# A change to a kernel

A Trainium2 kernel in Tile. Each change is traced through the code before it is run; then its result is given, and at the end why.

## The inputs

From the reference program:

~~~python
D_MODEL = 1024
BATCH = 1
SEQ = 512
DEPTH = 2
N_MIXERS = 2
EPS = 1e-6
LRU_WIDTH = 1280
LRU_BLOCKS = 10
LRU_BLOCK_W = LRU_WIDTH // LRU_BLOCKS
LRU_CONV = 4
LRU_C = 8.0
N_HEADS = 16
HEAD_DIM = 64
N_KV = 4
GROUP = N_HEADS // N_KV
N_BRANCH = 3
CMP_BLOCK = 32
CMP_STRIDE = 16
CMP_HIDDEN = 256
SEL_BLOCK = 64
N_SELECT = 8
WINDOW = 512
Q_BLOCK = 64
FORCED_BONUS = 1e4
NEG = -1e30
Q_COLS = N_HEADS * HEAD_DIM
KV_COLS = 2 * N_KV * HEAD_DIM
NSA_IN = Q_COLS + N_BRANCH * KV_COLS + N_BRANCH * N_HEADS
D_FF = 3072
FFN_CONV = 3
kernel_name = "hybrid_rglru_nsa_convffn"
_drawn_inputs = setup_inputs
def setup_inputs(seed: int = 0) -> dict:
    key = jax.random.key(seed)
    ks = iter(jax.random.split(key, 32))
    n_a = len(range(0, DEPTH, N_MIXERS))
    n_b = len(range(1, DEPTH, N_MIXERS))
    def nrm(shape, scale):
        return jax.random.normal(next(ks), shape, jnp.float32) * scale
    def gain(shape):
        return 1.0 + nrm(shape, 0.05)
    x = nrm((BATCH, SEQ, D_MODEL), 1.0)
    lru_norm_g = gain((n_a, D_MODEL))
    lru_w_in = nrm((n_a, D_MODEL, 2 * LRU_WIDTH), D_MODEL ** -0.5)
    lru_conv_w = nrm((n_a, LRU_CONV, LRU_WIDTH), LRU_CONV ** -0.5)
    lru_conv_b = nrm((n_a, LRU_WIDTH), 0.02)
    lru_gate_w = nrm((n_a, 2, LRU_BLOCKS, LRU_BLOCK_W, LRU_BLOCK_W), LRU_BLOCK_W ** -0.5)
    lru_gate_b = nrm((n_a, 2, LRU_WIDTH), 0.1)
    a_c = jax.random.uniform(next(ks), (n_a, LRU_WIDTH), jnp.float32, 0.9, 0.999)
    s = a_c ** (1.0 / LRU_C)
    lru_a_param = jnp.log(s) - jnp.log1p(-s)
    lru_w_out = nrm((n_a, LRU_WIDTH, D_MODEL), LRU_WIDTH ** -0.5)
    nsa_norm_g = gain((n_b, D_MODEL))
    nsa_w_in = nrm((n_b, D_MODEL, NSA_IN), D_MODEL ** -0.5)
    nsa_cmp_pos = nrm((n_b, 2, CMP_BLOCK, HEAD_DIM), 0.1)
    nsa_cmp_w1 = nrm((n_b, 2, CMP_BLOCK * HEAD_DIM, CMP_HIDDEN), (CMP_BLOCK * HEAD_DIM) ** -0.5)
    nsa_cmp_b1 = nrm((n_b, 2, CMP_HIDDEN), 0.02)
    nsa_cmp_w2 = nrm((n_b, 2, CMP_HIDDEN, HEAD_DIM), CMP_HIDDEN ** -0.5)
    nsa_w_out = nrm((n_b, Q_COLS, D_MODEL), Q_COLS ** -0.5)
    ffn_norm_g = gain((DEPTH, D_MODEL))
    ffn_w_in = nrm((DEPTH, D_MODEL, 2 * D_FF), D_MODEL ** -0.5)
    ffn_conv_w = nrm((DEPTH, FFN_CONV, D_FF), FFN_CONV ** -0.5)
    ffn_conv_b = nrm((DEPTH, D_FF), 0.02)
    ffn_w_out = nrm((DEPTH, D_FF, D_MODEL), D_FF ** -0.5)
    final_norm_g = gain((D_MODEL,))
    return {"x": x, "lru_norm_g": lru_norm_g, "lru_w_in": lru_w_in, "lru_conv_w": lru_conv_w,
            "lru_conv_b": lru_conv_b, "lru_gate_w": lru_gate_w, "lru_gate_b": lru_gate_b,
            "lru_a_param": lru_a_param, "lru_w_out": lru_w_out, "nsa_norm_g": nsa_norm_g,
            "nsa_w_in": nsa_w_in, "nsa_cmp_pos": nsa_cmp_pos, "nsa_cmp_w1": nsa_cmp_w1,
            "nsa_cmp_b1": nsa_cmp_b1, "nsa_cmp_w2": nsa_cmp_w2, "nsa_w_out": nsa_w_out,
            "ffn_norm_g": ffn_norm_g, "ffn_w_in": ffn_w_in, "ffn_conv_w": ffn_conv_w,
            "ffn_conv_b": ffn_conv_b, "ffn_w_out": ffn_w_out, "final_norm_g": final_norm_g}
def setup_inputs(seed=0):
    import zlib
    import numpy as np
    out = dict(_drawn_inputs(seed))
    spreads = {}
    factors = {'lru_gate_b': 3.014, 'nsa_norm_g': 2.73, 'nsa_cmp_b1': 8.0, 'ffn_conv_b': 3.863}
    for name, (base, spread) in spreads.items():
        noise = np.random.default_rng([zlib.crc32(name.encode()), seed]).standard_normal(out[name].shape)
        drawn = base * np.exp(spread * noise) if base else spread * noise
        out[name] = __import__('jax').numpy.asarray(drawn.astype(out[name].dtype))
    for name, factor in factors.items():
        out[name] = (out[name] * factor).astype(out[name].dtype)
    return out
~~~

## The kernel

This version passes the check below. Parts that the changes do not touch are left out, as marked.

~~~python
from contextlib import ExitStack
import numpy as np
import concourse.bass as bass
import concourse.bacc as bacc
import concourse.tile as tile
from concourse import mybir
from concourse.bass_utils import run_bass_kernel_spmd
F32 = mybir.dt.float32
F32R = mybir.dt.float32r
AF = mybir.ActivationFunctionType
ALU = mybir.AluOpType
AX = mybir.AxisListType
NEG = -1e30
NT = 512
KD = 8
NB = 10
NF = 24
DMA = 3
SSQ = (1, 1, 1, 1)
GB = 2
# ... lines 21 to 30 left out
LAT_V = (0.8, 1.6, 2.5)
# ... lines 32 to 35 left out
EVAC = 0.72
# ... lines 37 to 62 left out
P_FW, P_FB = 120, 264
P_B1, P_POS = 312, 316
P_END = 380
C_ID, C_D, C_DC, C_SC, C_ROW, C_ONE, C_SL = 0, 128, 640, 768, 776, 777, 778
C_END = 794
def constants():
    c = np.zeros((128, C_END), np.float32)
    p = np.arange(128)[:, None]
    c[:, C_ID:C_ID + 128] = np.eye(128)
    d = np.arange(512)[None] - 384 - p
    c[:, C_D:C_D + 512] = np.where(d <= 0, d, NEG)
    for i in range(4):
        t = 128 * i + p
        j = np.arange(32)[None]
        dd = np.where((16 * j + 31 <= t) & (j < 31), 16 * j + 15.5 - t, NEG)
# ... lines 78 to 81 left out
    c[:, C_ROW] = np.arange(128) >= 31
    c[:, C_ONE] = 1.0
    c[:, C_SL:C_SL + 16] = SLOPE
    return c
class Trunk:
    def __init__(self, ctx, tc, a, stages):
        self.ctx, self.tc, self.a, self.stages = ctx, tc, a, stages
        self.nc = tc.nc
        nc = self.nc
        self.T, self.V, self.S, self.G = nc.tensor, nc.vector, nc.scalar, nc.gpsimd
        ep = lambda **k: ctx.enter_context(tc.tile_pool(**k))
        self.cp = ep(name="cp", bufs=1)
        self.wp = ep(name="wp", bufs=2)
        self.np_ = ep(name="np", bufs=2)
        self.pp = ep(name="pp", bufs=1, space=bass.MemoryType.PSUM)
    def ring(self, *banks):
        banks = list(banks)
        def new():
            banks.append(banks.pop(0))
            return self.pp.tile([128, NT], F32, name=f"bank{banks[-1]}")
# ... lines 102 to 108 stand in the diff
                w.append((a["lru_in"][NB + n], 1024, True))
# ... lines 110 to 130 stand in the diff
            return self.wx.tile([128, 1024], dt, name=name + "x")
        return self.wp.tile([128, 1024], dt, name=name)
    def _dma(self, i):
        src, n, sp = self.ws[i]
        raw = self.wtile(i, F32, "wraw")
        self.wraw[i] = raw
        if i > 0:
            self.nc.sync.dma_start(raw[:, :n], src)
    def _split(self, i):
        src, n, sp = self.ws[i]
        raw = self.wraw.pop(i)
        hi = self.wtile(i, F32R, "whi")
        lo = self.wtile(i, F32R, "wlo")
        for c in ([slice(0, n // 2), slice(n // 2, n)] if i == 0 else [slice(0, n)]):
            self.S.activation(hi[:, c], raw[:, c], AF.Copy)
            (self.G.tensor_sub if self.manual and WLO else self.V.tensor_sub)(lo[:, c], raw[:, c], hi[:, c].bitcast(F32))
        self.wt[i] = (hi, lo)
    def w(self):
        i = self.wi
        self.wi += 1
        if self.manual:
            return self.wt.pop(i)
        while self.wd < min(i + DMA, len(self.ws)):
            self._dma(self.wd)
            self.wd += 1
        while self.wsp < min(i + 1 + self.spl, len(self.ws)):
            with self.tc.high_priority(offset=HP):
                self._split(self.wsp)
            self.wsp += 1
        return self.wt.pop(i)
    def ahead(self):
        if self.wsp < len(self.ws):
            self._split(self.wsp)
            self.wsp += 1
            if self.wd < min(self.wsp + 1, len(self.ws)):
                self._dma(self.wd)
                self.wd += 1
    def mm3(self, ps, wh, wl, xh, xl, first, last):
        mm = self.T.matmul
        mm(ps, wh, xh, start=first, stop=False)
        mm(ps, wh, xl, start=False, stop=False)
        mm(ps, wl, xh, start=False, stop=last)
    def proj(self, ps, w, xs, ks, nk=KD, M=128, off=0):
        hi, lo = w
        for j, k in enumerate(ks):
            xh, xl = xs[k]
            sl = slice(j * M, (j + 1) * M)
            self.mm3(ps, hi[:, sl], lo[:, sl], xh, xl, k == 0, k == nk - 1)
    def tact(self, out, in_, func, **k):
        ins = self.S.activation(out, in_, func, **k)
        ins = getattr(ins, "ins", ins)
        grp = {AF.Tanh: AF.Sigmoid}.get(func, func)
        if grp == self.tgrp:
            deps = [] if self.manual else self.tins[:1]
        else:
            deps, self.tins, self.tgrp = self.tins, [], grp
        for d in deps:
            self.tc.add_manual_dep(ins, d, mybir.DependencyInfo(
                mybir.DependencyClass.NoSync, mybir.DependencyReason.DATA), reason="table order")
        self.tins.append(ins.name)
    def norm_begin(self, gcol):
        self.gcol = gcol
        self.ssum = self.np_.tile([128, NT], F32, name="ssum", bufs=1)
        self.xs = [None] * KD
# ... lines 195 to 198 left out
    def norm_split(self, k):
        x = self.x[k]
        g = self.prm[:, self.gcol + k:self.gcol + k + 1]
        xh = self.cp.tile([128, NT], F32R, name=f"xh{k}")
        xl = self.cp.tile([128, NT], F32R, name=f"xl{k}")
        self.S.activation(xh, x, AF.Copy, scale=g)
        self.V.scalar_tensor_tensor(xl, x, g, xh.bitcast(F32), op0=ALU.mult, op1=ALU.subtract)
        self.xs[k] = (xh, xl)
    def norm_sq(self, k, first):
# ... lines 208 to 210 left out
        else:
            sq = self.np_.tile([128, NT], F32, name="sq")
            self.S.activation(sq, x, AF.Square)
            self.sq_eng.tensor_add(self.ssum, self.ssum, sq)
    def norm_finish(self, newps):
        T, V = self.T, self.V
        ps = newps()
        parts = [self.ssum] + ([self.ssum2] if self.ssum2 is not None else [])
        self.ssum2 = None
        for t in range(4):
            for j, s in enumerate(parts):
                T.matmul(ps[:, t:t + 1], s[:, 128 * t:128 * t + 128], self.cst[:, C_ONE:C_ONE + 1],
                         start=(j == 0), stop=(j == len(parts) - 1))
        v = self.np_.tile([128, 4], F32, name="nv", bufs=1)
        V.tensor_scalar(v, ps[:, :4], 1.0 / 1024.0, 1e-6, op0=ALU.mult, op1=ALU.add)
        self.rtok = self.np_.tile([128, 4], F32, name="rtok", bufs=1)
        self.G.tensor_tensor(self.rtok, v, self.mhalf, op=ALU.pow)
    def norm_spread(self, newps):
        T = self.T
        ps = newps()
        for t in range(4):
            T.matmul(ps[:, 128 * t:128 * t + 128], self.rtok[:, t:t + 1].to_broadcast([128, 128]),
                     self.ident, start=True, stop=True)
        self.rbc = self.np_.tile([128, NT], F32, name="rbc", bufs=1)
        self.S.activation(self.rbc, ps, AF.Copy)
    def start(self):
        nc, a = self.nc, self.a
        self.prm = self.cp.tile([128, P_END], F32, name="prm")
# ... lines 239 to 241 left out
        self.tins, self.tgrp, self.manual = [], None, False
# ... lines 243 to 247 left out
        src, n, _ = self.ws[0]
# ... lines 249 to 251 left out
        for k in range(KD):
            nc.sync.dma_start(self.x[k], a["x"][k])
            if k == 1:
                nc.sync.dma_start(self.wraw[0][:, h1], src[:, h1])
            if k == 4:
                self._dma(1)
                self.wd = 2
        nc.scalar.dma_start(self.cst, a["cst"])
        nc.scalar.dma_start(self.prm[:, P_CW:], a["prm"][:, P_CW:])
        self.ident = self.cst[:, C_ID:C_ID + 128]
    def warm_up(self, n):
        z = self.np_.tile([128, NT], F32R, name="ssum", bufs=1)
        self.V.memset(z.bitcast(F32), 0.0)
        ps = self.ring(7)()
        for _ in range(n):
            self.T.matmul(ps, z[:, :128], z, start=True, stop=True)
    def run(self):
        wx = ExitStack()
        extra = lambda: wx.enter_context(self.tc.tile_pool(name="wx", bufs=1))
        self.wx = extra()
        self.warm_up(WARM)
        self.start()
        st = self.stages
        g0 = {"lru": P_LRUG, "ffn0": P_FFNG, "nsa": P_NSAG, "ffn1": P_FFNG + 8}
        seq = [s for s in ("lru", "ffn0", "nsa", "ffn1") if s in st]
        self.norm_begin(g0[seq[0]])
        self.sq_eng = self.V
        self.ssum2 = self.np_.tile([128, NT], F32, name="rbc", bufs=1)
        for k in range(KD):
            self.norm_split(k)
            if k < KG:
                sq = self.ssum2 if k == 0 else self.np_.tile([128, NT], F32, name="sq")
                self.G.tensor_mul(sq, self.x[k], self.x[k])
                if k > 0:
                    self.G.tensor_add(self.ssum2, self.ssum2, sq)
            else:
                self.norm_sq(k, k == KG)
            if k in (0, 4):
                self._split(self.wsp)
# ... lines 291 to 312 stand in the diff
            if m == 0:
                self.norm_begin(self.next_g)
            self.norm_add(m, self.next_split)
    def final(self, ts, newps, sq=None):
        T, V, prm = self.T, self.V, self.prm
        n = (ts.stop - ts.start) // 128
        parts = [self.ssum[:, ts]] + ([sq] if sq is not None else [])
        ps = newps()
        for t in range(n):
            for j, p in enumerate(parts):
                T.matmul(ps[:, t:t + 1], p[:, 128 * t:128 * t + 128], self.cst[:, C_ONE:C_ONE + 1],
                         start=(j == 0), stop=(j == len(parts) - 1))
        v = self.np_.tile([128, 4], F32, name="fv")
        V.tensor_scalar(v[:, :n], ps[:, :n], 1.0 / 1024.0, 1e-6, op0=ALU.mult, op1=ALU.add)
        rt = self.np_.tile([128, 4], F32, name="frt")
        self.G.tensor_tensor(rt[:, :n], v[:, :n], self.mhalf[:, :n], op=ALU.pow)
        yield
        ps = newps()
        for t in range(n):
            T.matmul(ps[:, 128 * t:128 * t + 128], rt[:, t:t + 1].to_broadcast([128, 128]),
                     self.ident, start=True, stop=True)
        for k in range(KD):
            x = self.x[k][:, ts]
            if "raw" not in self.stages:
                V.scalar_tensor_tensor(x, x, prm[:, P_FING + k:P_FING + k + 1], ps[:, :128 * n],
                                       op0=ALU.mult, op1=ALU.mult)
            (self.nc.scalar if k % 2 else self.nc.sync).dma_start(self.a["out"][k][:, ts], x)
    def lru(self):
        S, V, G, T, prm = self.S, self.V, self.G, self.T, self.prm
        with ExitStack() as s:
            hp = s.enter_context(self.tc.tile_pool(name="lru_h", bufs=1))
            p = s.enter_context(self.tc.tile_pool(name="lru_t", bufs=2))
            newacc, newg = self.ring(*range(6)), self.ring(6, 7)
            col = lambda c: prm[:, c:c + 1]
            py, px, pg = {}, {}, {}
            y, xc, xcs, r, ig, u, sq = {}, {}, {}, {}, {}, {}, {}
            hy = {}
            def project(d, n):
                d[n] = newacc()
# ... lines 352 to 355 left out
            def conv(n):
                xr = p.tile([128, NT], F32, name="xr")
                V.tensor_mul(xr, px[n], self.rbc)
                xc[n] = p.tile([128, NT], F32, name="xc", bufs=3)
                S.activation(xc[n], xr, AF.Identity, scale=col(P_CW + 30 + n), bias=col(P_CB + n))
                for k in (2, 1, 0):
                    d = 3 - k
                    V.scalar_tensor_tensor(xc[n][:, d:], xr[:, :NT - d], col(P_CW + 10 * k + n),
                                           xc[n][:, d:], op0=ALU.mult, op1=ALU.add)
                ch = p.tile([128, NT], F32R, name="ch")
                cl = p.tile([128, NT], F32R, name="cl")
                S.activation(ch, xc[n], AF.Copy)
                V.tensor_sub(cl, xc[n], ch.bitcast(F32))
                xcs[n] = (ch, cl)
            gw = {}
            def gate_w(n):
                raw = p.tile([128, 256], F32, name="graw", bufs=GB)
                self.nc.sync.dma_start(raw, self.a["lru_gate"][n])
                hi = p.tile([128, 256], F32R, name="ghi", bufs=GB)
                lo = p.tile([128, 256], F32R, name="glo", bufs=GB)
# ... lines 376 to 378 left out
            def gate_mm(n):
                hi, lo = gw.pop(n)
# ... lines 381 to 383 left out
                for j in range(2):
                    ps = newg()
                    sl = slice(128 * j, 128 * j + 128)
# ... lines 387 to 399 left out
            def sqrts(ns):
                for n in ns:
                    sq[n] = p.tile([128, NT], F32, name="sqr", bufs=5)
# ... lines 403 to 414 left out
            def back3(n):
                hh = hp.tile([128, NT], F32R, name=f"hh{n}")
                hl = hp.tile([128, NT], F32R, name=f"hl{n}")
# ... lines 418 to 421 left out
            late = []
            def at(d, *fs):
                while len(late) <= d:
                    late.append([])
                late[d] += fs
# ... lines 427 to 438 left out
            last = {g[-1]: g for g in groups}
# ... lines 440 to 460 left out
            def outp(ps, w, ks, off=0):
                hi, lo = w
                for j, k in enumerate(ks):
                    sl = slice(off + j * 128, off + j * 128 + 128)
# ... lines 465 to 467 left out
            if NB - 2 in last:
                burst(last[NB - 2])
            while late:
# ... lines 471 to 473 left out
            burst(last[NB - 1])
            while late:
                tick()
            po = {}
            for h, ms in enumerate((range(DEF), range(DEF, KD))):
                for m in ms:
                    po[m] = newacc()
                    outp(po[m], self.w(), range(KA))
                w = self.w()
                for j in range(4):
                    m = 4 * h + j
                    outp(po[m], w, range(KA, NB), 128 * (NB - KA) * j)
                    self.resid(m, po[m])
    def softplus(self, hp):
        V, S = self.V, self.S
        t = lambda nm: hp.tile([128, NB], F32, name="sp_" + nm)
        z, nz, mx, ab, ex = t("z"), t("nz"), t("mx"), t("ab"), t("ex")
        V.tensor_scalar(z, self.prm[:, P_AP:P_AP + NB], -1.0, None, op0=ALU.mult)
        V.tensor_scalar(mx, z, 0.0, None, op0=ALU.max)
        V.scalar_tensor_tensor(ab, z, -1.0, z, op0=ALU.mult, op1=ALU.max)
        self.tact(ex, ab, AF.Exp, scale=-1.0)
        d, q, q2, po = t("d"), t("q"), t("q2"), t("po")
        V.tensor_scalar(d, ex, 2.0, None, op0=ALU.add)
        V.reciprocal(d, d)
        V.tensor_mul(q, ex, d)
        V.tensor_mul(q2, q, q)
        V.tensor_scalar(po, q2, 2.0 / 17.0, 2.0 / 15.0, op0=ALU.mult, op1=ALU.add)
        for k in (13, 11, 9, 7, 5, 3, 1):
            V.tensor_mul(po, po, q2)
            V.tensor_scalar(po, po, 2.0 / k, None, op0=ALU.add)
        V.tensor_mul(po, po, q)
        V.tensor_add(po, po, mx)
        sp = hp.tile([128, 2, NB], F32, name="sp")
# ... lines 507 to 567 stand in the diff
        a = self.a
        i = lambda m: (a["nsa_in"][m], 1024, True)
        w = [i(m) for m in (8, 9, 10, 11)]
        w += [(a["nsa_v"][c], 1024, True) for c in range(4)]
        w += [(a["nsa_g"], 384, True)]
        w += [i(m) for m in (12, 14, 0, 1)]
        w += [i(x if k == 'q' else 13 + 2 * x[0]) for k, x, *_ in FILL if k in 'qk']
        w += [(a["nsa_out"][h, m], 1024, True) for h in range(2) for m in range(KD // 2)]
        return w
    def nsa(self):
        S, V, G, T, prm, cst = self.S, self.V, self.G, self.T, self.prm, self.cst
        tc, a = self.tc, self.a
        with ExitStack() as s:
            kp = s.enter_context(tc.tile_pool(name="nsa_k", bufs=1))
            qp = s.enter_context(tc.tile_pool(name="nsa_q", bufs=4))
            K2h = [kp.tile([128, 2, NT], F32R, name=f"K2h{g}") for g in range(4)]
            K2l = [kp.tile([128, 2, NT], F32R, name=f"K2l{g}") for g in range(4)]
            V2 = kp.tile([128, 4, 2, 4, 128], F32R, name="V2")
# ... lines 586 to 589 left out
            def project():
                ps = newacc()
                self.proj(ps, self.w(), self.xs, range(KD))
                return ps
            def q_parts(m, ps, e="V"):
                st = {}
                sub = V.tensor_sub if e == "V" else self.G.tensor_sub
                def qn():
                    st["qn"] = qp.tile([128, NT], F32, name="qn", bufs=1)
                    V.scalar_tensor_tensor(st["qn"], ps(), cst[:, C_SC + m:C_SC + m + 1], self.rbc,
                                           op0=ALU.mult, op1=ALU.mult)
                def ahi():
                    qa = Q[2 * m] = qp.tile([128, NT], F32R, name="qa")
                    S.activation(qa[:64], st["qn"][:64], AF.Copy)
                def bhi():
                    qb = Q[2 * m + 1] = qp.tile([128, NT], F32R, name="qb")
                    S.activation(qb[64:], st["qn"][64:], AF.Copy)
# ... lines 607 to 613 left out
            def k_parts(br, j, ps, e="V"):
                st = {}
                sub = V.tensor_sub if e == "V" else self.G.tensor_sub
# ... lines 617 to 619 left out
                def hi(gg, o):
                    S.activation(K2h[2 * j + gg][64 * o:64 * o + 64, br], st["kn"][64 * gg:64 * gg + 64], AF.Copy)
                def lo(gg, o):
# ... lines 623 to 639 left out
            cp = cs.enter_context(tc.tile_pool(name="nsa_c", bufs=1))
            newT, newS, newO, afill = (self.ring(*b) for b in ((4, 5, 6), (2, 3), (0, 1), (7,)))
            newacc = self.ring(4, 5, 6, 7)
            Gt = [cp.tile([128, 16, 4, 31], F32, name=f"G{kv}") for kv in range(2)]
            first = [project()]
# ... lines 645 to 647 left out
            for kv in range(2):
                for j in range(2):
                    ps = first[j] if kv == 0 else project()
                    t0 = cp.tile([128, NT], F32, name="t0", bufs=2)
                    V.tensor_mul(t0, ps, self.rbc)
                    tv = t0.rearrange("p (c l) -> p l c", l=16)
                    for gg in range(2):
                        b = 64 * gg
                        for par in range(2):
                            ob = 64 * par
                            for hf in range(2):
                                src = tv[b:b + 64, par::2, hf:hf + 31]
                                pc = P_POS + 32 * kv + 16 * par + 8 * hf
                                pos = prm[b:b + 64, pc:pc + 8].unsqueeze(2).to_broadcast([64, 8, 31])
                                eng = V if hf == 0 else G
# ... lines 663 to 665 left out
            def load_w1(n):
                w1.append(cp.tile([128, 1024], F32, name="w1", bufs=4))
# ... lines 668 to 673 left out
            for c in range(4):
                hi, lo = self.w()
                for kk in range(2):
                    k = 2 * c + kk
                    xh, xl = self.xs[k]
                    sl = slice(512 * kk, 512 * kk + 512)
                    for t in range(4):
                        ts = slice(128 * t, 128 * t + 128)
# ... lines 682 to 746 left out
            ap_ = s.enter_context(tc.tile_pool(name="nsa_a", bufs=2))
            newP = lambda dt: ap_.tile([128, NT], dt, name="P", bufs=NP)
            oT = {}
            todo = []
            def at(step, eng, f):
                todo.append((step, "SVGT".index(eng), len(todo), f))
            def perform():
                for step, eng, n, f in sorted(todo):
                    f()
                todo.clear()
# ... lines 757 to 775 left out
                    st["X"] = ap_.tile([128, NT], F32, name="X", bufs=1)
                    dt = cst[:, C_DC:C_DC + 128].rearrange("p (i c) -> p i c", c=32)
                    V.tensor_add(v4(st["X"]), v4(st["pc"]), dt.unsqueeze(2).to_broadcast([128, 4, 4, 32]))
# ... lines 779 to 782 left out
                    V.tensor_sub(v3(st["X"]), v3(st["X"]), st["mx"].unsqueeze(2).to_broadcast([128, 16, 32]))
# ... lines 784 to 786 left out
                        self.G.tensor_mul(v4(st["X"])[:, i], v4(st["X"])[:, i], sl)
# ... lines 788 to 794 left out
                    self.G.tensor_mul(v3(st["X"]), v3(st["X"]), sm.to_broadcast([128, 16, 32]))
# ... lines 796 to 853 left out
                            V.tensor_tensor_reduce(pt[:, sl], st["sp", b][:, sl],
                                                   cst[:, C_D + 384 - 128 * i:C_D + 512], -SLOPE[4 * g + r],
                                                   3e38, ALU.add, ALU.min, accum_out=st["nm"][:, br, r:r + 1])
# ... lines 857 to 931 left out
                    (V if OLO == "V" else G).tensor_sub(ol[:, :, qs], st["o"], oh[:, :, qs].bitcast(F32))
# ... lines 933 to 936 left out
            def proj_in(kind, x):
                def run(t0, t1):
                    st = {}
                    steps = [t0 + GAP + (t1 - t0 - 2 * GAP) * k / (KD - 1) for k in range(KD)]
                    def ch(k):
                        if k == 0:
                            st["ps"], st["w"] = afill(), self.w()
                        if k == 2:
                            self.ahead()
                        hi, lo = st["w"]
                        sl = slice(128 * k, 128 * k + 128)
                        self.mm3(st["ps"], hi[:, sl], lo[:, sl], *self.xs[k], k == 0, k == KD - 1)
                    for k in range(KD):
                        at(steps[k], "T", lambda k=k: ch(k))
                    s1 = steps[-1] + EVAC
                    if kind == "q":
                        parts = q_parts(x, lambda: st["ps"], QLO)
                    else:
                        parts = k_parts(*x, lambda: st["ps"], KLO)
                    for d, e, f in parts:
                        at(s1 + d, e, f)
                return run
            wout = {}
            def proj_out(hf, m, newps):
                def run(t0, t1):
                    st = {}
                    steps = [t0 + GAP + (t1 - t0 - 2 * GAP) * k / 3 for k in range(4)]
                    def ch(j):
                        if j == 0:
                            st["ps"] = newps()
                            if m % 2 == 0:
                                wout[hf] = self.w()
                        if j == 1 and self.manual and m % 2 == 0:
                            self.ahead()
                        hi, lo = wout[hf]
                        sl = slice(512 * (m % 2) + 128 * j, 512 * (m % 2) + 128 * j + 128)
                        oh, ol = oT[2 * hf + j // 2]
                        self.mm3(st["ps"], hi[:, sl], lo[:, sl], oh[:, j % 2], ol[:, j % 2], j == 0, j == 3)
                    for j in range(4):
                        at(steps[j], "T", lambda j=j: ch(j))
                    at(steps[-1] + EVAC, "V", lambda: self.resid(m, st["ps"], last=(hf == 1)))
# ... lines 978 to 984 left out
            for (g, i, brs, w, n), (s0, sn) in zip(win, slots):
# ... lines 986 to 989 left out
                ts = [w + n * j / len(kts) for j in range(len(kts))]
# ... lines 991 to 993 left out
            for kind, x, t0, t1 in FILL:
                if kind == "c":
                    compressed(x, t0, gs[x] + CMP)
                elif kind == "o":
                    proj_out(0, x, afill)(t0, t1)
                else:
                    proj_in(kind, x)(t0, t1)
            compressed(0, CMP0, gs[0] + CMP)
            with tc.manual_schedule():
                self.manual = True
                perform()
            self.manual = False
            for m in range(KD):
                proj_out(1, m, newT)(0, 4)
                perform()
def body(tc, a, stages=("lru", "ffn0", "nsa", "ffn1")):
    with ExitStack() as ctx:
        Trunk(ctx, tc, a, stages).run()
def pack(inputs):
    f = {k: np.asarray(v) for k, v in inputs.items()}
    kt = lambda w, m: w.reshape(-1, 128, m, 128).transpose(2, 1, 0, 3)
    c = np.ascontiguousarray
    col = lambda v: v.reshape(-1, 128).T
    d = {}
    d["x"] = c(f["x"][0].T.reshape(8, 128, 512))
    prm = [col(f["lru_norm_g"][0]), col(f["nsa_norm_g"][0]), col(f["ffn_norm_g"][0]),
           col(f["ffn_norm_g"][1]), col(f["final_norm_g"])]
    prm += [col(f["lru_conv_w"][0, k]) for k in range(4)]
    prm += [col(f["lru_conv_b"][0])]
    prm += [col(f["lru_gate_b"][0, j]) for j in range(2)]
    prm += [col(f["lru_a_param"][0])]
    prm += [col(f["ffn_conv_w"][l, k]) for l in range(2) for k in range(3)]
    prm += [col(f["ffn_conv_b"][l]) for l in range(2)]
    prm += [col(f["nsa_cmp_b1"][0, j]) for j in range(2)]
    for kv in range(2):
        for par in range(2):
            q = f["nsa_cmp_pos"][0, kv, par::2].T
            prm.append(np.concatenate([q, q], 0))
    d["prm"] = c(np.concatenate(prm, 1))
    d["cst"] = constants()
    d["lru_in"] = c(kt(f["lru_w_in"][0], 20)).reshape(20, 128, 1024)
    d["lru_gate"] = c(f["lru_gate_w"][0].transpose(1, 2, 0, 3)).reshape(10, 128, 256)
# ... lines 1036 to 1044 stand in the diff
    d["nsa_in"] = c(kt(np.concatenate(wq, 1), 16)).reshape(16, 128, 1024)
    wv = np.concatenate([w[:, 1792:2048], w[:, 2304:2560]], 1)
    d["nsa_v"] = c(wv.reshape(4, 2, 128, 512).transpose(0, 2, 1, 3)).reshape(4, 128, 1024)
    d["nsa_g"] = c(w[:, 2560:].reshape(8, 128, 48).transpose(1, 0, 2)).reshape(128, 384)
    w1 = f["nsa_cmp_w1"][0].reshape(2, 4, 4, 128, 256)
    d["cmp_w1"] = c(w1.transpose(0, 1, 3, 2, 4)).reshape(2, 4, 128, 1024)
    w2 = f["nsa_cmp_w2"][0].reshape(2, 2, 128, 64)
    w2 = np.concatenate([w2, w2], 3)
    d["cmp_w2"] = c(w2.transpose(2, 0, 1, 3)).reshape(128, 512)
    wo = f["nsa_w_out"][0].reshape(2, 4, 128, 8, 128)
    wo = wo.transpose(0, 3, 2, 1, 4).reshape(2, 4, 2, 128, 512)
    d["nsa_out"] = c(wo.transpose(0, 1, 3, 2, 4)).reshape(2, 4, 128, 1024)
    return d
def kernel(**inputs):
    nc = bacc.Bacc("TRN2", target_bir_lowering=False, num_devices=1)
    arrays, a = {}, {}
    for name, v in pack(inputs).items():
# ... lines 1062 to 1069 left out
    return np.ascontiguousarray(o.reshape(1024, 512).T)[None]
~~~

## The check

Each version is built for the chip and then run in the instruction-level simulator with its race detector on. The run must end, and the outputs must be finite and agree with the reference within bounds. A version can fail by a data race, a semaphore race, a deadlock, NaN or inf, wrong values, a read of memory that it has not written, or a refusal by the build. The simulator fills memory that was never written with NaN and refuses most reads of bytes that still belong to an earlier tile. Tile gives a tile its slot at its first write; tiles of one tag take their slots in the order in which the code first writes them, while other ready work may be reordered; a deadlock over slots is found when the kernel is built.

## Change 1, to the kernel above

~~~diff
--- before.py
+++ after.py
@@ -102,7 +102,6 @@
         return new
     def plan(self):
         a, w = self.a, []
-        nsa = (0, 0)
         if "lru" in self.stages:
             for n in range(NB):
                 w.append((a["lru_in"][n], 1024, True))
@@ -110,21 +109,16 @@
             oa = [(a["lru_oa"][m], 128 * KA, True) for m in range(KD)]
             ob = [(a["lru_ob"][h], 512 * (NB - KA), True) for h in range(2)]
             w += oa[:DEF] + ob[:1] + oa[DEF:] + ob[1:]
+        nx = len(w)
         for l in range(2):
             if l == 1 and "nsa" in self.stages:
-                n0 = len(w)
                 w += self.nsa_plan()
-                nsa = (n0, len(w) + DMA)
             if f"ffn{l}" in self.stages:
-                for f in range(NF):
-                    w.append((a["ffn_in"][l, f], 1024, True))
-                    w.append((a["ffn_in"][l, NF + f], 1024, True))
-                for m in range(KD):
-                    for c in range(3):
-                        w.append((a["ffn_out"][l, m, c], 1024, True))
+                for q in range(NF):
+                    w.append((a["ffn_out"][l, q], 1024, True))
         self.ws, self.wi, self.wd, self.wsp = w, 0, 0, 0
         self.wraw, self.wt = {}, {}
-        self.wx_in = lambda i: not nsa[0] <= i < nsa[1]
+        self.wx_in = lambda i: i < nx
         self.spl = 2
     def wtile(self, i, dt, name):
         if i % 3 == RX and self.wx_in(i):
@@ -291,22 +285,20 @@
                 self.wsp += 1
         for s, nx in zip(seq, seq[1:] + [None]):
             self.next_g = g0[nx] if nx else P_FING
-            self.next_split = nx is not None
+            self.next_split = nx is not None and nx[:3] != "ffn"
+            self.last = nx is None
             self.sq_eng = self.G if SSQ[seq.index(s)] else self.V
             if s == "lru":
                 self.lru()
-            elif s == "nsa":
                 wx.close()
                 self.spl = 1
+            elif s == "nsa":
                 self.nsa()
-                self.wx = extra()
-                self.spl = 2
             else:
                 self.ffn(int(s[-1]))
-        if self.next_split or seq[-1][:3] != "ffn":
+        if seq[-1][:3] != "ffn":
             for _ in self.final(slice(0, NT), self.ring(0, 1)):
                 pass
-        wx.close()
     def resid(self, m, ps, last=True):
         self.V.tensor_add(self.x[m], ps, self.x[m])
         if last:
@@ -507,61 +499,272 @@
         V.tensor_scalar(sp[:, 0], po, 4.0, None, op0=ALU.mult)
         V.tensor_scalar(sp[:, 1], po, -8.0, None, op0=ALU.mult)
         return sp
+    def ffn_x(self, j, sp, hp):
+        S, V = self.S, self.V
+        g = lambda k: self.prm[:, self.gcol + k:self.gcol + k + 1]
+        raw = [sp.tile([128, 1024], F32, name="sg" + e) for e in "st"]
+        blk = lambda i: raw[i // 4][:, 256 * (i % 4):256 * (i % 4) + 256]
+        b11, d1, d2, b21, t3, b22, t4, b12 = (blk(i) for i in range(8))
+        lo, hi = slice(0, 256), slice(256, 512)
+        for b, k, ts in ((b12, 0, hi), (b11, 0, lo), (b22, 1, hi), (b21, 1, lo)):
+            S.activation(b, self.x[2 * j + k][:, ts], AF.Copy, scale=g(2 * j + k))
+        V.tensor_sub(d1, b11, b12)
+        V.scalar_tensor_tensor(d2, b22, -1.0, d1, op0=ALU.mult, op1=ALU.subtract)
+        V.tensor_sub(t3, b22, b12)
+        V.scalar_tensor_tensor(t4, d2, -1.0, b21, op0=ALU.mult, op1=ALU.subtract)
+        his, los = [], []
+        for n, (c0, c1) in enumerate(((0, 512), (512, 1024), (1024, 1792))):
+            if n < 2:
+                hi = self.cp.tile([128, NT], F32R, name=f"xh{2 * j + n}")
+                lo = self.cp.tile([128, NT], F32R, name=f"xl{2 * j + n}")
+            else:
+                hi = hp.tile([128, 768], F32R, name=f"xth{j}")
+                lo = hp.tile([128, 768], F32R, name=f"xtl{j}")
+            src = raw[c0 // 1024][:, c0 % 1024:c0 % 1024 + c1 - c0]
+            S.activation(hi, src, AF.Copy)
+            V.tensor_sub(lo, src, hi.bitcast(F32))
+            for c in range(0, c1 - c0, 256):
+                his.append(hi[:, c:c + 256])
+                los.append(lo[:, c:c + 256])
+        return his, los
     def ffn(self, l):
-        S, V, prm = self.S, self.V, self.prm
+        S, V, G, T, prm, tc = self.S, self.V, self.G, self.T, self.prm, self.tc
         col = lambda c: prm[:, c:c + 1]
         with ExitStack() as s:
-            hp = s.enter_context(self.tc.tile_pool(name=f"ffn_h{l}", bufs=1))
-            p = s.enter_context(self.tc.tile_pool(name=f"ffn_t{l}", bufs=2))
-            newacc = self.ring(*range(8))
-            h = []
+            pool = lambda n, b: s.enter_context(tc.tile_pool(name=f"{n}{l}", bufs=b, reuse_waits="tile"))
+            hp = pool("ffn_h", 1)
+            p = pool("ffn_t", 2)
+            ep = pool("ffn_e", 1)
+            xp = pool("ffn_x", 1)
+            ip = pool("ffn_w", 2)
+            sp = pool("ffn_s", 1)
+            newR, newW, newO = self.ring(0, 1), self.ring(2, 3), self.ring(4, 5, 6, 7)
+            raws, sums, wts = {}, {}, {}
+            def w_dma(f):
+                raws[f] = ip.tile([128, 2048], F32, name="wa")
+                self.nc.sync.dma_start(raws[f], self.a["ffn_in"][l, f])
+                wts[f] = {}
+            A11, A12, A22, A21 = (slice(512 * i, 512 * i + 512) for i in range(4))
+            def w_sum(f, n):
+                w = raws[f]
+                if n % 2 == 0:
+                    sums[f, "st"[n // 2]] = sp.tile([128, 1024], F32, name="sg" + "st"[n // 2])
+                one = lambda i: sums[f, "st"[i // 2]][:, 512 * (i % 2):512 * (i % 2) + 512]
+                if n == 0:
+                    G.tensor_add(one(0), w[:, A21], w[:, A22])
+                elif n == 1:
+                    V.tensor_add(one(1), one(0), w[:, A11])
+                elif n == 2:
+                    G.tensor_add(one(2), w[:, A11], w[:, A21])
+                else:
+                    V.tensor_add(one(3), one(1), w[:, A12])
+            def w_src(f, k):
+                if k in "st":
+                    return sums[f, k], 1024
+                return (raws[f][:, :1024], 1024) if k == "a" else (raws[f][:, A22], 512)
+            def w_hi(f, k):
+                src, n = w_src(f, k)
+                hi = (ep if k == "d" else sp).tile([128, n], F32R, name="wh" + k)
+                S.activation(hi, src, AF.Copy)
+                wts[f][k] = [hi]
+            def w_lo(f, k):
+                src, n = w_src(f, k)
+                lo = (ep if k == "d" else sp).tile([128, n], F32R, name="wl" + k)
+                V.tensor_sub(lo, src, wts[f][k][0].bitcast(F32))
+                wts[f][k].append(lo)
+            def o_split(e, end):
+                i = self.wsp
+                if i >= min(end, len(self.ws)):
+                    return
+                if e == "S":
+                    hi = self.wtile(i, F32R, "whi")
+                    S.activation(hi, self.wraw[i], AF.Copy)
+                    self.wt[i] = (hi,)
+                else:
+                    lo = self.wtile(i, F32R, "wlo")
+                    hi = self.wt[i][0]
+                    V.tensor_sub(lo, self.wraw.pop(i), hi.bitcast(F32))
+                    self.wt[i] = (hi, lo)
+                    self.wsp += 1
+                    o_load()
+            def o_load():
+                while self.wd < min(self.wsp + 2, len(self.ws)):
+                    self._dma(self.wd)
+                    self.wd += 1
+            w_dma(0)
+            for n in range(4):
+                w_sum(0, n)
+            for k in "astd":
+                w_hi(0, k)
+                w_lo(0, k)
+            w_dma(1)
+            X = [self.ffn_x(j, sp, ep if j == 3 else xp) for j in range(KD // 2)]
+            todo = []
+            def at(step, eng, f):
+                todo.append((step, "VSGTP".index(eng), len(todo), f))
+            def perform():
+                for step, eng, n, f in sorted(todo):
+                    f()
+                todo.clear()
+            h = {}
+            PROD = {"P1": ("a", 0, 0), "Q5": ("s", 0, 1), "Q6": ("s", 512, 2), "P2": ("a", 512, 3),
+                    "P7": ("t", 0, 4), "P3": ("t", 512, 5), "Q4": ("d", 0, 6)}
+            def product(f, name, out, first, js=range(4)):
+                k, c, b = PROD[name]
+                wh, wl = wts[f][k]
+                for j in js:
+                    sl = slice(c + 128 * j, c + 128 * j + 128)
+                    xh, xl = X[j][0][b], X[j][1][b]
+                    mm = lambda w, x, st: T.matmul(out, w, x, start=st, stop=True, skip_group_check=True)
+                    mm(wh[:, sl], xh, first and j == 0)
+                    mm(wh[:, sl], xl, False)
+                    mm(wl[:, sl], xh, False)
+            def in_step(f, t0):
+                st = {}
+                lo, hi = slice(0, 256), slice(256, 512)
+                R = lambda: st["R"][:, lo]
+                W = lambda c: st["W"][:, c]
+                def pe(t, name, where, first=False, js=range(4)):
+                    def run():
+                        if name == "P1" and 0 in js:
+                            st["R"] = newR()
+                        if name == "Q5" and 0 in js:
+                            st["W"] = newW()
+                        product(f, name, R() if where == "R" else W(where), first, js)
+                    at(t0 + t, "T", run)
+                if f == 0:
+                    pe(-.3, "P1", "R", True, range(3))
+                    pe(-.2, "Q5", hi, True, range(3))
+                    pe(-.1, "P2", lo, False, range(3))
+                    pe(0, "P1", "R", False, range(3, 4))
+                    pe(1.37, "Q5", hi, False, range(3, 4))
+                else:
+                    pe(0, "P1", "R", True)
+                    pe(1.37, "Q5", hi, True)
+                pe(2.74, "Q6", "R")
+                pe(4.1, "P2", lo, False, range(3, 4) if f == 0 else range(4))
+                pe(O1, "P7", "R")
+                pe(O1 + 1.37, "P3", hi)
+                pe(O1 + 2.74, "Q4", "R")
+                def first():
+                    st["a"] = p.tile([128, NT], F32, name="a")
+                    S.activation(st["a"][:, lo], R(), AF.Copy)
+                def q5():
+                    st["c"] = p.tile([128, 256], F32, name="c")
+                    S.activation(st["c"], W(hi), AF.Copy)
+                at(t0 + 1.5, "S", first)
+                at(t0 + 2.9, "S", q5)
+                at(t0 + 4.3, "S", lambda: S.activation(st["a"][:, hi], R(), AF.Copy))
+                e = t0 + O1 + 1.5
+                at(e, "V", lambda: V.tensor_add(st["c"], R(), st["c"]))
+                e += 1.4
+                at(e, "V", lambda: V.tensor_add(st["a"], st["W"], st["a"]))
+                at(e + .75, "V", lambda: V.tensor_mul(st["a"], st["a"], self.rbc))
+                c = P_FW + 72 * l + f
+                def tap():
+                    st["t"] = p.tile([128, NT], F32, name="t")
+                    S.activation(st["t"], st["a"], AF.Identity, scale=col(c + 48), bias=col(P_FB + 24 * l + f))
+                def conv(k):
+                    d = 2 - k
+                    V.scalar_tensor_tensor(st["t"][:, d:], st["a"][:, :NT - d], col(c + 24 * k),
+                                           st["t"][:, d:], op0=ALU.mult, op1=ALU.add)
+                at(e + 1.6, "S", tap)
+                at(e + 2.5, "V", lambda: conv(1))
+                at(e + 3.3, "V", lambda: conv(0))
+                at(e + 4.2, "S", lambda: self.tact(st["t"], st["t"], AF.Gelu_apprx_tanh))
+                at(e + 5.0, "G", lambda: G.tensor_mul(st["t"], st["t"], self.rbc))
+                def out1(half):
+                    ts = lo if half == 0 else hi
+                    V.scalar_tensor_tensor(st["a"][:, ts], R() if half == 0 else st["c"], -1.0, st["t"][:, ts],
+                                           op0=ALU.mult, op1=ALU.mult)
+                at(e + 6.8, "V", lambda: out1(0))
+                at(e + 7.2, "V", lambda: out1(1))
+                def hhi():
+                    hh = hp.tile([128, NT], F32R, name=f"fh{f % 8}")
+                    S.activation(hh, st["a"], AF.Copy)
+                    h[f] = [hh]
+                def hlo():
+                    hl = hp.tile([128, NT], F32R, name=f"fl{f % 8}")
+                    V.tensor_sub(hl, st["a"], h[f][0].bitcast(F32))
+                    h[f].append(hl)
+                at(e + 7.7, "S", hhi)
+                at(e + 8.5, "V", hlo)
+                n = f + 1
+                if n < NF:
+                    if n + 1 < NF:
+                        at(t0 + 1.6, "P", lambda: w_dma(n + 1))
+                    at(t0 - 1.4, "G", lambda: w_sum(n, 0))
+                    at(t0 + .3, "V", lambda: w_sum(n, 1))
+                    at(t0 + .1, "G", lambda: w_sum(n, 2))
+                    at(t0 + 1.8, "V", lambda: w_sum(n, 3))
+                    for k, t in (("s", 4.6), ("a", 5.9), ("t", O1 + 2.9), ("d", O1 + 4.2)):
+                        at(t0 + t, "S", lambda k=k: w_hi(n, k))
+                        at(t0 + t + 1.1, "V", lambda k=k: w_lo(n, k))
+            o, ow = {}, {}
+            def o_mm(g, m, fs, ts=slice(0, NT)):
+                hi, lo = ow[m // 2]
+                for i in fs:
+                    sl = slice(512 * (m % 2) + 128 * i, 512 * (m % 2) + 128 * i + 128)
+                    hh, hl = h[4 * g + i]
+                    self.mm3(o[m][:, :ts.stop - ts.start], hi[:, sl], lo[:, sl], hh[:, ts], hl[:, ts],
+                             i == 0, i == 3)
+            def o_step(g, m, t):
+                def run():
+                    if m % 2 == 0:
+                        ow[m // 2] = self.wt.pop(self.wi)
+                        self.wi += 1
+                    o[m] = newO()
+                    o_mm(g, m, range(4))
+                at(t, "T", run)
+                at(t + 2.95, "V", lambda: self.resid(m, o[m], last=False))
+            wb, t0 = self.wi, 0.
             for f in range(NF):
-                pa = newacc()
-                self.proj(pa, self.w(), self.xs, range(KD))
-                if f == 0:
-                    self.norm_finish(newacc)
-                pb = newacc()
-                self.proj(pb, self.w(), self.xs, range(KD))
-                if f == 0:
-                    self.norm_spread(newacc)
-                ar = p.tile([128, NT], F32, name="ar")
-                V.tensor_mul(ar, pa, self.rbc)
-                t = p.tile([128, NT], F32, name="t")
-                c = P_FW + 72 * l + f
-                S.activation(t, ar, AF.Identity, scale=col(c + 48), bias=col(P_FB + 24 * l + f))
-                for k in (1, 0):
-                    d = 2 - k
-                    V.scalar_tensor_tensor(t[:, d:], ar[:, :NT - d], col(c + 24 * k), t[:, d:],
-                                           op0=ALU.mult, op1=ALU.add)
-                self.tact(t, t, AF.Gelu_apprx_tanh)
-                b = p.tile([128, NT], F32, name="b")
-                V.tensor_mul(b, pb, self.rbc)
-                V.tensor_mul(b, b, t)
-                hh = hp.tile([128, NT], F32R, name=f"fh{f}")
-                hl = hp.tile([128, NT], F32R, name=f"fl{f}")
-                S.activation(hh, b, AF.Copy)
-                V.tensor_sub(hl, b, hh.bitcast(F32))
-                h.append((hh, hl))
-            for m in range(KD if self.next_split else KD - 1):
-                ps = newacc()
-                for c in range(3):
-                    self.proj(ps, self.w(), h, range(8 * c, 8 * c + 8), nk=NF)
-                self.resid(m, ps)
-            if not self.next_split:
+                g = f // 4 - 1
+                late = f % 4 == 0
+                O1 = 5.5 + (2.75 if g >= 0 and not late else 0)
+                in_step(f, t0)
+                if g >= 0:
+                    for e in range(2):
+                        o_step(g, 2 * (f % 4) + e, t0 + (5.5 if e == 0 and not late else O1 + 4.1 + 2.75 * (e if late else 0)))
+                    at(t0 + 5.6, "S", lambda f=f: o_split("S", wb + f - 2))
+                    at(t0 + 6.8, "V", lambda f=f: o_split("V", wb + f - 2))
+                t0 += 9.6 + (5.5 if g >= 0 else 0)
+            at(4.0, "P", o_load)
+            at(3.0, "T", lambda: self.norm_finish(newO))
+            at(7.0, "T", lambda: self.norm_spread(newO))
+            with tc.manual_schedule():
+                self.manual = True
+                perform()
+            self.manual = False
+            g = NF // 4 - 1
+            for m in range(4):
+                if m % 2 == 0:
+                    ow[m // 2] = self.w()
+                o[m] = newO()
+                o_mm(g, m, range(3))
+            for m in range(KD - self.last):
+                if m < 4:
+                    o_mm(g, m, range(3, 4))
+                else:
+                    if m % 2 == 0:
+                        ow[m // 2] = self.w()
+                    o[m] = newO()
+                    o_mm(g, m, range(4))
+                self.resid(m, o[m])
+            if self.last:
                 m = KD - 1
-                ws = [self.w() for c in range(3)]
                 fin = iter(())
                 for hf in range(2):
                     ts = slice(256 * hf, 256 * hf + 256)
-                    hs = [(a[:, ts], b[:, ts]) for a, b in h]
-                    ps = newacc()
-                    for c in range(3):
-                        self.proj(ps[:, :256], ws[c], hs, range(8 * c, 8 * c + 8), nk=NF)
-                        next(fin, None)
-                    V.tensor_add(self.x[m][:, ts], ps[:, :256], self.x[m][:, ts])
+                    o[m] = newO()
+                    o_mm(g, m, range(2), ts)
+                    next(fin, None)
+                    o_mm(g, m, range(2, 4), ts)
+                    next(fin, None)
+                    V.tensor_add(self.x[m][:, ts], o[m][:, :256], self.x[m][:, ts])
                     sq = self.np_.tile([128, NT], F32, name="sq")
                     S.activation(sq[:, :256], self.x[m][:, ts], AF.Square)
-                    fin = self.final(ts, newacc, sq[:, :256])
+                    fin = self.final(ts, newO, sq[:, :256])
                 for _ in fin:
                     pass
     def nsa_plan(self):
@@ -1036,9 +1239,11 @@
     wo = kt(f["lru_w_out"][0], 8).reshape(8, 128, 1280)
     d["lru_oa"], d["lru_ob"] = c(wo[:, :, :128 * KA]), c(
         wo[:, :, 128 * KA:].reshape(2, 4, 128, -1).transpose(0, 2, 1, 3).reshape(2, 128, -1))
-    d["ffn_in"] = c(np.stack([kt(f["ffn_w_in"][l], 48) for l in range(2)])).reshape(2, 48, 128, 1024)
-    d["ffn_out"] = c(np.stack([kt(f["ffn_w_out"][l], 8).reshape(8, 128, 3, 1024).transpose(0, 2, 1, 3)
-                               for l in range(2)]))
+    fi = f["ffn_w_in"].reshape(2, 4, 2, 128, 2, NF, 128).transpose(0, 5, 3, 4, 2, 1, 6)
+    d["ffn_in"] = c(np.stack([fi[:, :, :, 0, 0], fi[:, :, :, 0, 1], fi[:, :, :, 1, 1], fi[:, :, :, 1, 0]],
+                             3)).reshape(2, NF, 128, 2048)
+    fo = f["ffn_w_out"].reshape(2, 6, 4, 128, 4, 2, 128).transpose(0, 1, 4, 3, 5, 2, 6)
+    d["ffn_out"] = c(fo).reshape(2, NF, 128, 1024)
     w = f["nsa_w_in"][0]
     kv = 1024 + 512 * np.arange(3)
     wq = [w[:, :1024], w[:, 1024:1536], w[:, 1536:1792], w[:, 2048:2304]]
~~~

### Trace

1. Hunks in order.
 - `plan`: `nx = len(w)` after the lru entries; 24 `ffn_out` entries per layer; `ffn_in` leaves the stream; `wx_in` becomes `i < nx`.
 - `run`: `next_split` is false before an ffn, `self.last` is new, and `wx` closes for good after lru with `spl = 1`.
 - `ffn_x`: input combinations in tags `sgs`, `sgt`, `xh*`, `xl*`, `xth*`, `xtl*`.
 - `ffn`: seven products per f, banks 0-1 (R), 2-3 (W), 4-7 (O), under `manual_schedule`; h lives in `fh{f % 8}`.
 - `pack`: new layouts for `ffn_in` and `ffn_out`.

2. Does the packing match the slices? `fi` after the transpose is (l, f, p, half, k, j, c). The stack order is 00, 01, 11, 10, which gives A11, A12, A22, A21 at 512 columns each with j inside, as `A11, A12, A22, A21` slices it. Row 256j+128k+p belongs to `self.x[2 * j + k]`, as `ffn_x` reads it. `fo` is (l, g, pair, p, m parity, i, c), so entry 4g+m//2 has column 512*(m%2)+128*i, as in `o_mm`. Both match.

3. Is the seven-product algebra right? `w_sum` gives s1=A21+A22, s2=s1+A11, s3=A11+A21, s4=s2+A12. The blocks are d1=B11-B12, d2=-B22-d1, t3=B22-B12, t4=-d2-B21; blocks 0..6 are b11, d1, d2, b21, t3, b22, t4. This is Winograd's form with the second weight row negated: Q5=s1·d1, Q6=s2·d2, P7=s3·t3, P3=s4·B22, Q4=A22·t4 all enter with plus.
 R goes P1, P1+Q6, +P7, +Q4. Then `a` low = P1+P2 = C11, `a` high = P1+Q6+Q5+P3 = C12, `c` = P1+Q6+P7+Q5 = -C22, and final R = -C21. `out1` multiplies by -1.0, restoring the sign. `rbc` is applied once to each half of the product. Correct.

4. PSUM bits: can a start clear a live sum? Q5 starts W on columns 256:512 and P2 then writes 0:256 without start. The Trainium skill's PSUM page says a first matmul clears the whole bank's bits, not data, and a clear bit means overwrite. P2 always follows Q5's start (1.37 then 4.1; for f=0, -.2 then -.1), so P2 overwrites stale data and Q5 j=3 and P3 later add. The f=0 R group starts once at -.3; its j=3 part at 0 adds. Sound.

5. Are the snapshots of R taken between the right products? For O1=5.5: P1 0, copy 1.5, Q6 2.74, copy 4.3, P7 5.5, add 7.0, Q4 8.24, `a` add 8.4 after P3 at 6.87. For O1=8.25 the second half shifts together. The Q5 copy at 2.9 precedes P3. Each Vector instruction has at most one PSUM input, and G has none. Closed.

6. Manual order makes slot reuse strict: is any new first write emitted before the old tile's last read?
 - `sgs`: rewritten at t0-1.4, old last read at previous t0+5.7 with period 9.6, so 8.2 > 5.7.
 - `sgt`: rewritten at 9.7, last read 9.5 (O1 5.5); with O1 8.25, 15.2 against 12.25.
 - `wa`, two slots: f+2 loaded at 11.2 relative to t0(f-1), last read by `wld` at 10.8; with O1 8.25, 16.7 against 13.55.
 - `whs` 4.6 after Q6 2.74; `wha` 5.9 after P2 4.1; `wht` O1+2.9 after P3 O1+1.37; `whd` O1+4.2 after Q4 O1+2.74.
 - R: `out1(0)` at 15.2, reuse at 19.2. `a`: `hlo` at 16.9, reuse 20.7. `c`: 15.6 against 22.1.
 - `fh0`: read until f=7, rewritten in f=8.
 The margins are thin but each order holds.

7. Is h ready for the output products? f=3: `hlo` at t0+16.9, which is 7.3 into f=4; the late `o_step` is at 9.6. f=7: 19.65-15.1=4.55, before 9.6 of f=8. Last manual group g=4 runs at f=20..23; the tail takes g=5 with f 20..23 in `fh4..7`. Ready.

8. Output weights. After lru (`spl` 2) wsp=wb+2 and wd=wb+2. `o_load` at 4.0 loads wb+2, wb+3. At f=4 the end is wb+2, so no split; pop wb. f=5 splits wb+2 into the slot of wb, last read at f=4 12.35; pop wb+1. f=6 pops wb+2. f=23 pops wb+19 and leaves wsp=wb+21.
 After nsa (`spl` 1) wsp=wb+1: f=4 splits wb+1, f=5 pops it at 5.5. Both entries work, and no pop misses its key.

9. Does the tail deadlock? At m=2 `self.w()` emits the split of wb+22 while wb+20 and wb+21 hold both `whi` slots, and wb+20 is read again by `range(3, 4)`. This is after `self.manual = False`, outside the manual block; other ready work may be reordered, and those matmuls need h[23] and banks already held, not wb+22. The same holds for the split of item 31 at the end of lru if item 29 is in `wp`. No cycle.

10. Is `rbc` written before use? `norm_finish` 3.0, `norm_spread` 7.0, first multiply 9.15. The lambdas read `self.rbc` when performed. `gcol` comes from `norm_begin` at the preceding `resid` m=0. `next_split` false leaves `xs` unused by ffn; ffn0's tail splits again for nsa. `ffn_x`'s reads of `x` are emitted before the residual additions.

11. Space, per partition. cp: x 16384, xh/xl 32768, prm and cst about 4736, small mhalf; np about 8384; wp 24576: about 86880. ffn: h 32768, t 10240, e 10240, x 18432, w 16384, s 32768 = 120832. Total about 207712, under about 212,800. The old ffn had 98304 + 12288 + wx 12288 on the same base, about 209760, which passed; the new sum is lower.

12. The last output. m=7 uses halves; `o[m]` starts at i=0 over 256 columns; `ow[3]` was set at m=6; `final` advances with two `next` calls, to its `yield` and then to its end. Squares of m 0..6 are in `ssum`. `wx` closes when entries from nx on use `wp` only. Complete.

13. `reuse_waits="tile"` and `skip_group_check=True` cannot be judged from the printed lines. The riskiest new access is the `wa` reload at 11.2 against the 10.8 read, closed by its later step in the sorted order. Winograd sums add some rounding, but they are in fp32 with split products. The forecast is that it passes.

Verdict before the run: it passes the check (chance of passing: 80 in 100).

### Result

The version passed the check. It also gave the right result on a Trainium2 chip.

## Why change 1 passed

A near version deadlocked:

~~~text
DeadlockException: Deadlock detected!
Tile wa_1976 (needed by I-1977, InstDMACopy from kernel.py::545) is waiting for a slot of tag 'wa' (without tag= or offset=, a tile's tag is its name) of pool 'ffn_w0' (bufs=2); all of that tag's slots are held by wa_1723, wa_1845.
Tile sg_1911 (needed by I-1912, InstTensorTensor from kernel.py::555) is waiting for a slot of tag 'sg' (without tag= or offset=, a tile's tag is its name) of pool 'ffn_s0' (bufs=1); all of that tag's slots are held by sg_1803.
If the tiles on a line above must be live at the same time, raise bufs= for their tag or give some of them another tag.
  line 1271, in kernel: with tile.TileContext(nc) as tc:
~~~

From that version to this one (the hunks that bear on the fault; 3 others are left out):

~~~diff
--- before.py
+++ after.py
@@ -548,20 +548,19 @@
             def w_sum(f, n):
                 w = raws[f]
+                if n % 2 == 0:
+                    sums[f, "st"[n // 2]] = sp.tile([128, 1024], F32, name="sg" + "st"[n // 2])
+                one = lambda i: sums[f, "st"[i // 2]][:, 512 * (i % 2):512 * (i % 2) + 512]
                 if n == 0:
-                    sums[f] = sp.tile([128, 2048], F32, name="sg")
-                t = sums[f]
-                s1, s2, s3, s4 = (t[:, 512 * i:512 * i + 512] for i in range(4))
-                if n == 0:
-                    G.tensor_add(s1, w[:, A21], w[:, A22])
+                    G.tensor_add(one(0), w[:, A21], w[:, A22])
                 elif n == 1:
-                    V.tensor_add(s2, s1, w[:, A11])
+                    V.tensor_add(one(1), one(0), w[:, A11])
                 elif n == 2:
-                    G.tensor_add(s3, w[:, A11], w[:, A21])
+                    G.tensor_add(one(2), w[:, A11], w[:, A21])
                 else:
-                    V.tensor_add(s4, s2, w[:, A12])
-            SPLIT = {"a": (0, 0, 1024), "s": (1, 0, 1024), "t": (1, 1024, 2048), "d": (0, 1024, 1536)}
+                    V.tensor_add(one(3), one(1), w[:, A12])
             def w_src(f, k):
-                src, c0, c1 = SPLIT[k]
-                return (sums if src else raws)[f][:, c0:c1], c1 - c0
+                if k in "st":
+                    return sums[f, k], 1024
+                return (raws[f][:, :1024], 1024) if k == "a" else (raws[f][:, A22], 512)
             def w_hi(f, k):
                 src, n = w_src(f, k)
@@ -695,9 +694,9 @@
                     if n + 1 < NF:
                         at(t0 + 1.6, "P", lambda: w_dma(n + 1))
-                    at(t0 - 2.6, "G", lambda: w_sum(n, 0))
-                    at(t0 - .9, "V", lambda: w_sum(n, 1))
-                    at(t0 - .8, "G", lambda: w_sum(n, 2))
-                    at(t0 + 1.0, "V", lambda: w_sum(n, 3))
-                    for k, t in (("s", 4.6), ("a", 5.9), ("t", O1 + 2.9), ("d", O1 + 4.3)):
+                    at(t0 - 1.4, "G", lambda: w_sum(n, 0))
+                    at(t0 + .3, "V", lambda: w_sum(n, 1))
+                    at(t0 + .1, "G", lambda: w_sum(n, 2))
+                    at(t0 + 1.8, "V", lambda: w_sum(n, 3))
+                    for k, t in (("s", 4.6), ("a", 5.9), ("t", O1 + 2.9), ("d", O1 + 4.2)):
                         at(t0 + t, "S", lambda k=k: w_hi(n, k))
                         at(t0 + t + 1.1, "V", lambda k=k: w_lo(n, k))
~~~

It could most easily have broken at the `sg` reuse inside `tc.manual_schedule()`, where `sorted(todo)` fixes the order.

In the near version one `sg` tile of 2048 columns, `bufs=1`, held all four sums. With `f` in 1 to 3 (O1 5.5, period 9.6), measured from the previous `t0`, the next `w_sum(n, 0)` stood at 9.6-2.6 = 7.0. The last reader of the old sums, `w_lo` of "t", stood at 5.5+2.9+1.1 = 9.5. The new write needs the slot that a later-placed read must free. The message names `sg_1911` waiting on `sg_1803` for an InstTensorTensor. The pair is likely the first one, sums 2 against 1. The `wa` wait is likely a consequence, since its own order was sound: reload at 11.2, last read at 10.9.

Now `name="sg" + "st"[n // 2]` gives two tiles. `sgs` is rewritten at 8.2, after 5.7. `sgt` is rewritten at 9.7 (`t0 + .1`), after 9.5. At the old `t0 - .8` the `sgt` write would fall at 8.8, before 9.5 (not run). For O1 8.25 the pair is 15.2 against 12.25.

The deciding rule, that a slot is freed only after its last access, comes from the message and the code's order.

The trace in hindsight. Step 6 decided it: 8.2 against 5.7 for `sgs` and 9.7 against 9.5 for `sgt` recount correctly, and these two tags replace the one `sg` slot on which the near version deadlocked. Step 13 puts the `wa` reload forward, with a margin of 0.4; `sgt` has 0.2. The space sum of step 11 recounts to 207712. Step 9's remark on item 31 rests on `RX`, whose line is left out. The pass settles the doubt of step 13 about `reuse_waits="tile"` and `skip_group_check=True` for this kernel: the build takes them and the result is right, on the chip too.

To carry over. When a hand-ordered schedule rewrites a tile of a tag with `bufs=1`, compare the step of each next first write with the step of the old tile's last read, for every period and offset that the loop uses.
